# A change to a kernel

A Trainium2 kernel in Tile. Each change is traced through the code before it is run; then its result is given, and at the end why.

## The inputs

From the reference program:

~~~python
D_MODEL = 2048
BATCH = 1
SEQ = 256
DEPTH = 2
N_MIXERS = 2
N_ATTN_LAYERS = (DEPTH + N_MIXERS - 1) // N_MIXERS
N_RNN_LAYERS = DEPTH // N_MIXERS
GRID_W = 64
ROPE_THETA = 10000.0
HEAD_DIM = 128
N_Q_HEADS = D_MODEL // HEAD_DIM
N_KV_HEADS = 4
GQA_GROUP = N_Q_HEADS // N_KV_HEADS
Q_BLOCK = 128
ROPE_AXIS_DIM = HEAD_DIM // 2
ROPE_FREQS = ROPE_AXIS_DIM // 2
QKV_DIM = (N_Q_HEADS + 2 * N_KV_HEADS) * HEAD_DIM
D_RNN = D_MODEL
RNN_BLOCK_W = 256
RNN_BLOCKS = D_RNN // RNN_BLOCK_W
CONV_W = 4
CONV_LEFT = 2
CONV_RIGHT = CONV_W - 1 - CONV_LEFT
LRU_C = 8.0
D_FF = -(-8 * D_MODEL // (3 * 256)) * 256
EPS = 1e-6
kernel_name = "hybrid_axial_gqa_rglru_encoder"
_drawn_inputs = setup_inputs
def setup_inputs(seed: int = 0) -> dict:
    key = jax.random.key(seed)
    ks = jax.random.split(key, 24)
    f32 = jnp.float32
    def nrm(k, shape, fan_in):
        return jax.random.normal(k, shape, f32) * (fan_in ** -0.5)
    def small(k, shape, scale=0.01):
        return jax.random.normal(k, shape, f32) * scale
    u = jax.random.uniform(ks[15], (N_RNN_LAYERS, 2, D_RNN), f32, minval=0.9, maxval=0.999)
    s_lam = u ** (1.0 / LRU_C)
    rnn_lambda = jnp.log(s_lam) - jnp.log1p(-s_lam)
    return {
        "x": jax.random.normal(ks[0], (BATCH, SEQ, D_MODEL), f32),
        "norm_mix": 1.0 + small(ks[1], (DEPTH, D_MODEL), 0.02),
        "norm_ffn": 1.0 + small(ks[2], (DEPTH, D_MODEL), 0.02),
        "attn_w_qkv": nrm(ks[3], (N_ATTN_LAYERS, D_MODEL, QKV_DIM), D_MODEL),
        "attn_q_gain": 1.0 + small(ks[4], (N_ATTN_LAYERS, HEAD_DIM), 0.02),
        "attn_k_gain": 1.0 + small(ks[5], (N_ATTN_LAYERS, HEAD_DIM), 0.02),
        "attn_w_o": nrm(ks[6], (N_ATTN_LAYERS, N_Q_HEADS * HEAD_DIM, D_MODEL), N_Q_HEADS * HEAD_DIM),
        "rnn_w_in": nrm(ks[7], (N_RNN_LAYERS, D_MODEL, 2 * D_RNN), D_MODEL),
        "rnn_conv_w": nrm(ks[8], (N_RNN_LAYERS, CONV_W, D_RNN), CONV_W),
        "rnn_conv_b": small(ks[9], (N_RNN_LAYERS, D_RNN)),
        "rnn_w_a": nrm(ks[10], (N_RNN_LAYERS, 2, RNN_BLOCKS, RNN_BLOCK_W, RNN_BLOCK_W), RNN_BLOCK_W),
        "rnn_b_a": small(ks[11], (N_RNN_LAYERS, 2, D_RNN)),
        "rnn_w_i": nrm(ks[12], (N_RNN_LAYERS, 2, RNN_BLOCKS, RNN_BLOCK_W, RNN_BLOCK_W), RNN_BLOCK_W),
        "rnn_b_i": small(ks[13], (N_RNN_LAYERS, 2, D_RNN)),
        "rnn_lambda": rnn_lambda,
        "rnn_w_out": nrm(ks[14], (N_RNN_LAYERS, D_RNN, D_MODEL), D_RNN),
        "ffn_w_gate": nrm(ks[16], (DEPTH, D_MODEL, D_FF), D_MODEL),
        "ffn_w_up": nrm(ks[17], (DEPTH, D_MODEL, D_FF), D_MODEL),
        "ffn_w_down": nrm(ks[18], (DEPTH, D_FF, D_MODEL), D_FF),
    }
def setup_inputs(seed=0):
    import zlib
    import numpy as np
    out = dict(_drawn_inputs(seed))
    spreads = {}
    factors = {'norm_mix': 3.765,
     'norm_ffn': 2.669,
     'attn_q_gain': 8.0,
     'attn_k_gain': 8.0,
     'rnn_b_a': 44.938,
     'rnn_b_i': 32.626,
     'rnn_conv_b': 3.228}
    for name, (base, spread) in spreads.items():
        noise = np.random.default_rng([zlib.crc32(name.encode()), seed]).standard_normal(out[name].shape)
        drawn = base * np.exp(spread * noise) if base else spread * noise
        out[name] = __import__('jax').numpy.asarray(drawn.astype(out[name].dtype))
    for name, factor in factors.items():
        out[name] = (out[name] * factor).astype(out[name].dtype)
    return out
~~~

## The kernel

This version passes the check below.

~~~python
from contextlib import ExitStack
from functools import partial
import numpy as np
import concourse.bacc as bacc
import concourse.bass as bass
import concourse.tile as tile
from concourse import mybir
from concourse._compat import with_exitstack
from concourse.bass_utils import run_bass_kernel_spmd
F32 = mybir.dt.float32
F32R = mybir.dt.float32r
AF = mybir.ActivationFunctionType
ALU = mybir.AluOpType
AX = mybir.AxisListType
P = 128
S = 256
D = 2048
KT = D // P
NQ = 16
NKV = 4
GROUP = NQ // NKV
NBLK = 8
DFF = 5632
PARTS = [16, 14, 14]
HALF = 8
CHUNK = HALF * P
WIDE = 512
NW = D // WIDE
COMMON = {"nsq", "ssq", "nm", "nr", "rsq_s"}
EPS = 1e-6
LRU_C = 8.0
GRID_W = 64
WARM = 11
FIRST = 17
NORM = 9
TURN = 8
SPREAD = 22
KEYS = (24, 26, 30, 36)
VALUE = 21
USUAL = (17, 22, 17, 7)
LATE = ((10, 23, 15, 13), (5, 15, 17, 9))
GATE_BUFS = 4
WHEN = (18, 25, 32, 39, 42, 46, 50, 54, 58, 60, 62, 64, 66, 70, 74)
WHEN_LAST = (5, 9, 13, 17, 19, 20, 21, 24, 24, 25, 26, 27, 33, 39, 39)
PK = {}
_o = 0
for _n, _w in (
    ("norm_mix", 32), ("gains", 2), ("norm_ffn", 32), ("conv_w", 64), ("conv_b", 16),
    ("b_a", 32), ("b_i", 32), ("lam", 32),
):
    PK[_n] = _o
    _o += _w
PKW = _o
PK0 = 34
AXES = [64 * a + 32 * h + f for h in range(2) for a in range(2) for f in range(32)]
@with_exitstack
def trunk(ctx, tc, w, out):
    nc = tc.nc
    act, dve, pool, pe, sync = nc.scalar, nc.vector, nc.gpsimd, nc.tensor, nc.sync
    cst = ctx.enter_context(tc.tile_pool(name="cst", bufs=1))
    wp = ctx.enter_context(tc.tile_pool(name="wp", bufs=3))
    xp = ctx.enter_context(tc.tile_pool(name="xp", bufs=16))
    tp = ctx.enter_context(tc.tile_pool(name="tp", bufs=2))
    scope = [tp]
    ps_a = ctx.enter_context(tc.tile_pool(name="ps_a", bufs=4, space=bass.MemoryType.PSUM))
    ps_m = ctx.enter_context(tc.tile_pool(name="ps_m", bufs=4, space=bass.MemoryType.PSUM))
    uid = [0]
    def nm(s):
        uid[0] += 1
        return f"{s}_{uid[0]}"
    def tmp(tag, shape=(P, S), dt=F32, bufs=2):
        pl = tp if tag in COMMON else scope[-1]
        return pl.tile(list(shape), dt, tag=tag, name=nm(tag), bufs=bufs)
    newest = {}
    def follow(i, j):
        tc.add_manual_dep(
            i.ins, j.ins.name,
            mybir.DependencyInfo(mybir.DependencyClass.NoSync, mybir.DependencyReason.DATA),
            reason="order",
        )
    def load_half(src, pieces=1, then=None):
        raw = wp.tile([P, CHUNK], F32, tag="raw", name=nm("raw"), bufs=5)
        hi = wp.tile([P, CHUNK], F32R, tag="hi", name=nm("hi"), bufs=5)
        lo = wp.tile([P, CHUNK], F32R, tag="lo", name=nm("lo"), bufs=5)
        newest["load"] = sync.dma_start(out=raw.rearrange("p (a b) -> p a b", a=src.shape[1]), in_=src)
        for i in range(pieces):
            sl = slice(i * CHUNK // pieces, (i + 1) * CHUNK // pieces)
            if i == pieces - 1 and then:
                then()
            newest["cast"] = act.copy(hi[:, sl], raw[:, sl])
            dve.tensor_tensor(lo[:, sl], raw[:, sl], hi[:, sl].bitcast(F32), ALU.subtract)
        return hi, lo
    def halves(src):
        return [src[:, a : a + HALF, :] for a in range(0, KT, HALF)]
    def pairs(src):
        return [src[c] for c in range(src.shape[0])]
    def out_order(src):
        groups = [pairs(src[g]) for g in range(NW)]
        return groups[0][:-1] + groups[1][:-1] + groups[0][-1:] + groups[1][-1:] + sum(groups[2:], [])
    def ffn_order(l):
        at = np.cumsum([0] + PARTS) // 2
        units = [pairs(w[f"w_gu{l}"][i]) for i in range(at[-1])]
        seq = units[: at[1]]
        for p in range(len(PARTS)):
            more = units[at[p + 1] : at[p + 2]] if p + 1 < len(PARTS) else []
            seq += more[:1] + [pairs(w[f"w_down{l}_{p}"][g]) for g in range(NW)] + more[1:]
        return sum(seq, [])
    order = [w["w_k"][i] for i in range(2 * KT // 4)]
    order += sum((halves(w["w_qv"][h % 20]) for h in range(NQ, NQ + 20)), [])
    order += out_order(w["w_o"]) + ffn_order(0)
    for b in range(-1, NBLK):
        xin = range(2 * b + 2, 2 * b + 4) if b + 1 < NBLK else []
        yin = range(KT + 2 * b, KT + 2 * b + 2) if b >= 0 else []
        both = [halves(w["w_in"][c]) for c in (*xin, *yin)]
        order += sum(zip(*both), ()) if b < 0 else sum(both, [])
    order += out_order(w["w_out"]) + ffn_order(1)
    taken = [0]
    def half():
        n = taken[0]
        taken[0] += 1
        if n == 0:
            return load_half(order[n], 2, partial(load_x, 0, 4))
        if n < KT // 2 and n % 2 == 0:
            load_x(2 * n, 4)
        if n == KT // 2 - 2:
            load_tables()
        if n == KT // 2:
            follow(sync.dma_start(out=x_tm, in_=w["xt"]), newest["load"])
        if KT // 2 < n < KT // 2 + 3:
            token_squares(n - KT // 2 - 1)
        return load_half(order[n])
    def narrow():
        hi, lo = half()
        return [(hi[:, i * P : (i + 1) * P], lo[:, i * P : (i + 1) * P]) for i in range(HALF)]
    clock = [0]
    waiting = []
    def later(delay, fn):
        waiting.append((clock[0] + delay, fn))
    def step():
        clock[0] += 1
        due = [i for i, (t, _) in enumerate(waiting) if t <= clock[0]]
        if due:
            waiting.pop(due[0])[1]()
    def flush():
        while waiting:
            waiting.pop(0)[1]()
    def new_acc():
        return ps_a.tile([P, 2 * S], F32, tag="acc", name=nm("acc"))
    TURNED = ((0, 0), (0, 1), (1, 1), (1, 0))
    def blocks(acc, wt, xs, k0, total=KT):
        for i in range(0, len(wt), 2):
            last = k0 + i + 2 == total
            for n, (j, part) in enumerate(TURNED):
                k, w, stop = k0 + i + j, wt[i + j][part], last and n == 3
                if part:
                    pe.matmul(acc[:, S:], w, xs[k][:, :S], start=False, stop=stop)
                else:
                    pe.matmul(acc, w, xs[k], start=(k == 0), stop=stop)
                if n % 2:
                    step()
    def project(xs):
        acc = new_acc()
        for k0 in range(0, len(xs), HALF):
            blocks(acc, narrow(), xs, k0, len(xs))
        return acc
    def three(o, hi, lo, x, start, stop):
        pe.matmul(o, hi, x[:, :S], start=start, stop=False)
        pe.matmul(o, hi, x[:, S:], start=False, stop=False)
        pe.matmul(o, lo, x[:, :S], start=False, stop=stop)
    def project_sums(xs, n):
        banks = [new_acc() for _ in range(n)]
        for k0 in range(0, KT, HALF):
            for bank in banks:
                for k, (hi, lo) in enumerate(narrow(), k0):
                    three(bank[:, :S], hi, lo, xs[k], k == 0, k == KT - 1)
                    step()
        return [(bank[:, :S], bank[:, S:]) for bank in banks]
    def wide(accs, xs, k0, total):
        hi, lo = half()
        for j in range(CHUNK // WIDE):
            k = k0 + j
            wh, wl = (t[:, j * WIDE : (j + 1) * WIDE] for t in (hi, lo))
            for a in range(2):
                xh, xl = xs[k][:, a * P : (a + 1) * P], xs[k][:, S + a * P : S + (a + 1) * P]
                pe.matmul(accs[a], xh, wh, start=k == 0, stop=False)
                pe.matmul(accs[a], xl, wh, start=False, stop=False)
                step()
                pe.matmul(accs[a], xh, wl, start=False, stop=k == total - 1)
                step()
    def wide_project(xs, total):
        accs = [new_acc() for _ in range(2)]
        for k0 in range(0, total, 2):
            wide(accs, xs, k0, total)
        return accs
    def add_residual(g, accs, norm):
        for a in range(2):
            o = x_tm[:, a, g * WIDE : (g + 1) * WIDE]
            dve.tensor_tensor(o, o, accs[a], ALU.add)
        if norm is not None:
            norm.add(g)
    def output(xs, ready, norm, close):
        front = [[new_acc() for _ in range(2)] for _ in range(2)]
        for accs in front:
            for k0 in range(0, ready, 2):
                wide(accs, xs, k0, KT)
        flush()
        close()
        for g in range(NW):
            if g < 2:
                wide(front[g], xs, ready, KT)
            add_residual(g, front[g] if g < 2 else wide_project(xs, KT), norm)
        norm.finish()
    def evac(acc, tag):
        t = tmp(tag, bufs=3 if tag == "hy" else 2)
        act.copy(t, acc[:, S:])
        dve.tensor_tensor(t, acc[:, :S], t, ALU.add)
        return t
    def split(dst, src):
        dve.tensor_copy(dst[:, :S], src)
        dve.tensor_tensor(dst[:, S:], src, dst[:, :S].bitcast(F32), ALU.subtract)
    x_tm = cst.tile([P, 2, D], F32, tag="x", name="x")
    ident = cst.tile([P, P], F32, tag="ident", name="ident")
    pk = cst.tile([P, PKW], F32, tag="pk", name="pk")
    at = ctx.enter_context(ExitStack())
    ap = at.enter_context(tc.tile_pool(name="ap", bufs=2))
    scope.append(ap)
    xq = [ap.tile([P, 4, S], F32, tag=f"xq{k}", name=f"xq{k}", bufs=1) for k in range(KT // 4)]
    cn = ap.tile([P, 2 * S], F32, tag="cn", name="cn", bufs=1)
    ones = cst.tile([P, P], F32, tag="ones", name="ones")
    act.dma_start(out=pk[:, :PK0], in_=w["pk"][:, :PK0])
    pool.memset(ones, 1.0)
    idle = ps_m.tile([P, P], F32, tag="pm", name=nm("pm"))
    for i in range(WARM):
        pe.matmul(idle, ones, ones, start=True, stop=True)
    rope_c, rope_s = cn[:, :S], cn[:, S:]
    def col(name, i):
        o = PK[name] + i
        return pk[:, o : o + 1]
    class Norm:
        def __init__(self, gname, gofs):
            self.g = (gname, gofs)
            self.xs = []
            self.ss = tmp("ssq", (P, 2, NW))
        def scale(self, src):
            k = len(self.xs)
            g = col(self.g[0], self.g[1] + k)
            t = xp.tile([P, 2 * S], F32R, tag="xg", name=nm("xg"), bufs=16)
            act.activation(t[:, :S], src, AF.Copy, scale=g)
            dve.scalar_tensor_tensor(t[:, S:], src, g, t[:, :S].bitcast(F32), ALU.mult, ALU.subtract)
            self.xs.append(t)
        def square(self, g, a):
            sq = tmp("nsq", (P, WIDE))
            o = x_tm[:, a, g * WIDE : (g + 1) * WIDE]
            return act.activation(sq, o, AF.Square, accum_out=self.ss[:, a, g : g + 1])
        def add(self, g):
            later(TURN, partial(self.turn, g))
            for a in range(2):
                self.square(g, a)
        def turn(self, g):
            for i in range(2):
                pst = ps_m.tile([P, 2, S], F32, tag="pm", name=nm("pm"))
                for j in range(2):
                    c = g * WIDE + (2 * i + j) * P
                    for a in range(2):
                        pe.transpose(pst[:, j, a * P : (a + 1) * P], x_tm[:, a, c : c + P], ident)
                for j in range(2):
                    self.scale(pst[:, j, :])
        def mean(self):
            ms = tmp("nm", (P, 2))
            dve.tensor_reduce(ms, self.ss, AX.X, ALU.add)
            return ms
        def finish(self):
            ms = self.mean()
            dve.tensor_scalar(ms, ms, 1.0 / D, EPS, ALU.mult, ALU.add)
            self.r = rsqrt(ms, "nr")
        def spread(self):
            dg, pst = tmp("dg", bufs=1), ps_m.tile([P, 2 * S], F32, tag="pm", name=nm("pm"))
            for a in range(2):
                sl = slice(a * P, a * P + P)
                dve.tensor_scalar(dg[:, sl], ident, self.r[:, a : a + 1], None, ALU.mult)
                pe.matmul(pst[:, sl], ones, dg[:, sl], start=True, stop=True)
            self.row = tmp("row", bufs=1)
            act.copy(self.row, pst[:, :S])
    def rsqrt(v, tag):
        shape = v.shape
        r = tmp(tag, shape)
        t = tmp("rsq_t" if shape[1] == S else "rsq_s", shape)
        table_act(t, v, AF.Ln)
        table_act(r, t, AF.Exp, scale=-0.5)
        dve.tensor_tensor(t, v, r, ALU.mult)
        dve.scalar_tensor_tensor(t, t, -0.5, r, ALU.mult, ALU.mult)
        dve.scalar_tensor_tensor(r, t, 1.5, r, ALU.add, ALU.mult)
        return r
    prev = [None]
    def table_op(i):
        if prev[0] is not None:
            follow(i, prev[0])
        prev[0] = i
    def table_act(*a, **k):
        table_op(act.activation(*a, **k))
    def ln_exp_tables():
        table_op(act.preload_act_table_set("natural_log_exp_and_others"))
    ln_exp_tables()
    n0 = Norm("norm_mix", 0)
    def load_x(k0, n):
        a = k0 % 4
        sync.dma_start(out=xq[k0 // 4][:, a : a + n, :], in_=w["x"][:, k0 : k0 + n, :])
        for k in range(n):
            n0.scale(xq[k0 // 4][:, a + k, :])
    eb = ap.tile([P, S], F32, tag="eb", name="eb", bufs=1)
    ebt = ap.tile([P, 2], F32, tag="ebt", name="ebt", bufs=1)
    gq = ap.tile([P, 1], F32, tag="gq", name="gq", bufs=1)
    rope = []
    r_t = []
    def token_squares(a):
        for g in range(NW):
            follow(n0.square(g, a), newest["cast"])
    def load_tables():
        sync.dma_start(out=cn, in_=w["cn"][:, : 2 * S])
        sync.dma_start(out=ident, in_=w["cn"][:, 2 * S :])
        dve.tensor_scalar(gq, col("gains", 0), float(P) ** -0.5, None, ALU.mult)
        tabs = [ap.tile([P, S], F32, tag=f"rope{k}", name=f"rope{k}", bufs=1) for k in range(2)]
        for t, src in zip(tabs, (rope_c, rope_s)):
            act.activation(t, src, AF.Copy, scale=gq)
        for src in (rope_c, rope_s):
            act.activation(src, src, AF.Copy, scale=col("gains", 1))
        rope.extend([tabs, (rope_c, rope_s)])
    def first_rms():
        ms = n0.mean()
        dve.tensor_scalar(ebt, ms, EPS / D, EPS * EPS, ALU.mult, ALU.add)
        dg = eb
        for a in range(2):
            dve.tensor_scalar(dg[:, a * P : (a + 1) * P], ident, ebt[:, a : a + 1], None, ALU.mult)
        dve.tensor_scalar(ms, ms, 1.0 / D, EPS, ALU.mult, ALU.add)
        r_t.append(rsqrt(ms, "rt0"))
        keys_values()
        pst = ps_m.tile([P, 2 * S], F32, tag="pm", name=nm("pm"))
        for a in range(2):
            sl = slice(a * P, a * P + P)
            pe.matmul(pst[:, sl], ones, dg[:, sl], start=True, stop=True)
        act.copy(eb, pst[:, :S])
    k_acc = [new_acc() for _ in range(NKV)]
    for i in range(2 * KT // 4):
        wt = narrow()
        for j in range(2):
            blocks(k_acc[2 * (i % 2) + j], wt[4 * j : 4 * j + 4], n0.xs, 4 * (i // 2))
    later(FIRST, first_rms)
    def rope_sum(y, tabs, dst, eng=pool):
        c, s = tabs
        b = tmp("hb")
        for i in range(2):
            j = 1 - i
            eng.tensor_tensor(b[64 * j : 64 * j + 64], y[64 * i : 64 * i + 64], s[64 * i : 64 * i + 64], ALU.mult)
        eng.tensor_tensor(dst, y, c, ALU.mult)
        eng.tensor_tensor(dst, dst, b, ALU.add)
    def key(h, acc):
        y = evac(acc, "hy")
        sq = tmp("hsq" if h < 2 else "hq")
        act.activation(sq, y, AF.Square)
        pair = tmp("pr", (P, 2, S)) if h % 2 == 0 else None
        kf.extend([pair[:, i, :] for i in range(2)] if pair is not None else [])
        rope_sum(y, rope[1], kf[h], dve if h < 2 else pool)
        def stage():
            pst = ps_m.tile([P, 2 * S], F32, tag="pm", name=nm("pm"))
            pe.matmul(pst[:, :S], ones, sq, start=True, stop=True)
            v = tmp("fg")
            dve.scalar_tensor_tensor(v, pst[:, :S], 1.0 / P, eb, ALU.mult, ALU.add)
            dve.tensor_tensor(kf[h], kf[h], rsqrt(v, "fu"), ALU.mult)
            split(kT[h], kf[h])
        later(KEYS[h], stage)
    kf = []
    kT, vt = [], []
    def keys_values():
        kv = [ap.tile([P, 2, 2 * S], F32R, tag=f"xq{k}", name=f"kv{k}", bufs=1) for k in range(KT // 4)]
        kT.extend(kv[h // 2][:, h % 2, :] for h in range(NKV))
        vt.extend(kv[2 + h // 2][:, h % 2, :].rearrange("p (a b d) -> p a b d", a=2, b=2) for h in range(NKV))
    for h in range(NKV):
        key(h, k_acc[h])
    def value(h, acc):
        t = evac(acc, "hy")
        def stage():
            pst = ps_m.tile([P, 2 * S], F32, tag="pm", name=nm("pm"))
            for a in range(2):
                pe.transpose(pst[:, a * P : (a + 1) * P], t[:, a * P : (a + 1) * P], ident)
            for a in range(2):
                src, r = pst[:, a * P : (a + 1) * P], r_t[0][:, a : a + 1]
                act.activation(vt[h][:, 0, a, :], src, AF.Copy, scale=r)
                dve.scalar_tensor_tensor(vt[h][:, 1, a, :], src, r, vt[h][:, 0, a, :].bitcast(F32), ALU.mult, ALU.subtract)
        later(VALUE, stage)
    for h in range(NKV):
        value(h, project(n0.xs))
    sync.dma_start(out=pk[:, PK0:], in_=w["pk"][:, PK0:])
    def attend(h, acc, dst):
        late = h >= NQ - 1
        eng = dve if late else pool
        d_sum, d_sc, d_turn, d_val = LATE[h - NQ] if h >= NQ - 2 else USUAL
        g = h // GROUP
        y = evac(acc, "hy")
        q = tmp("hq")
        rope_sum(y, rope[0], q, eng)
        qs = tmp("qs", (P, 2 * S), F32R)
        split(qs, q)
        ms = tmp("ms", (P, 2))
        def sums():
            yt = ps_m.tile([P, 2, P], F32, tag="pm", name=nm("pm"))
            for a in range(2):
                pe.transpose(yt[:, a, :], y[:, a * P : (a + 1) * P], ident)
            for a in range(2):
                act.activation(yt[:, a, :], yt[:, a, :], AF.Square, accum_out=ms[:, a : a + 1])
        def scores():
            sc = ps_m.tile([P, 2, S], F32, tag="pm", name=nm("pm"))
            for a in range(2):
                three(sc[:, a, :], qs[:, a * P : (a + 1) * P], qs[:, S + a * P : S + (a + 1) * P], kT[g], True, True)
            v = tmp("hv2", (P, 2))
            dve.scalar_tensor_tensor(v, ms, 1.0 / P, ebt, ALU.mult, ALU.add)
            f = rsqrt(v, "hf2")
            mx = tmp("mx", (P, 2))
            dve.tensor_reduce(mx, sc, AX.X, ALU.max, negate=True)
            dve.tensor_tensor(mx, mx, f, ALU.mult)
            pr = tmp("pr", (P, 2, S))
            sm = tmp("sm", (P, 2))
            for a in range(2):
                o = slice(a, a + 1)
                table_act(pr[:, a, :], sc[:, a, :], AF.Exp, bias=mx[:, o], scale=f[:, o], accum_out=sm[:, o])
            rs = tmp("rs", (P, 2))
            dve.reciprocal(rs, sm)
            for a in range(2):
                eng.tensor_scalar(pr[:, a, :], pr[:, a, :], rs[:, a : a + 1], 1.0, ALU.mult, ALU.mult)
            def turn():
                pt = ps_m.tile([P, 2, S], F32, tag="pm", name=nm("pm"))
                for b in range(2):
                    for a in range(2):
                        pe.transpose(pt[:, b, a * P : (a + 1) * P], pr[:, a, b * P : (b + 1) * P], ident)
                pT = [tmp(f"pT{b}", (P, 2 * S), F32R) for b in range(2)]
                for b in range(2):
                    act.copy(pT[b][:, :S], pt[:, b, :])
                    dve.tensor_tensor(pT[b][:, S:], pt[:, b, :], pT[b][:, :S].bitcast(F32), ALU.subtract)
                def values():
                    po = ps_m.tile([P, 2 * S], F32, tag="pm", name=nm("pm"))
                    for b in range(2):
                        three(po[:, :S], vt[g][:, 0, b, :], vt[g][:, 1, b, :], pT[b], b == 0, b == 1)
                    split(dst, po[:, :S])
                later(d_val, values)
            later(d_turn, turn)
        later(d_sum, sums)
        later(d_sc, scores)
    def act_pair():
        return xp.tile([P, 2, 2 * S], F32R, tag="act", name=nm("act"), bufs=9)
    def act_tiles(n):
        return [t[:, i, :] for t in [act_pair() for _ in range(n // 2)] for i in range(2)]
    o_t = act_tiles(NQ)
    for h in range(NQ):
        attend(h, project(n0.xs), o_t[h])
    cs = cst.tile([P, 32], F32, tag="cs", name="cs")
    ncs = cst.tile([P, 32], F32, tag="ncs", name="ncs")
    def decay_constants():
        lam = pk[:, PK["lam"] : PK["lam"] + 32]
        e, s, s2, q = (tmp(f"lr{i}", (P, 32), bufs=1) for i in range(4))
        dve.tensor_scalar(s, lam, -1.0, None, ALU.mult)
        dve.tensor_tensor(e, lam, s, ALU.max)
        table_act(e, e, AF.Exp, scale=-1.0)
        dve.tensor_scalar(s2, e, 2.0, None, ALU.add)
        dve.reciprocal(s2, s2)
        dve.tensor_tensor(e, e, s2, ALU.mult)
        dve.tensor_tensor(s2, e, e, ALU.mult)
        dve.tensor_scalar(q, s2, 2.0 / 15.0, 2.0 / 13.0, ALU.mult, ALU.add)
        for d in (11, 9, 7, 5, 3, 1):
            dve.tensor_tensor(q, q, s2, ALU.mult)
            dve.tensor_scalar(q, q, 2.0 / d, None, ALU.add)
        dve.tensor_tensor(q, q, e, ALU.mult)
        dve.scalar_tensor_tensor(q, s, 0.0, q, ALU.max, ALU.add)
        dve.tensor_scalar(cs, q, LRU_C, None, ALU.mult)
        dve.tensor_scalar(ncs, q, -LRU_C, None, ALU.mult)
    def end_attention():
        decay_constants()
        at.close()
        scope.pop()
    nf = Norm("norm_ffn", 0)
    output(o_t, KT - 2, nf, end_attention)
    def ffn(norm, nxt):
        ft = ExitStack()
        scope.append(ft.enter_context(tc.tile_pool(name="fp", bufs=2)))
        def unit():
            accs = wide_project(norm.xs, KT)
            h, t = tmp("fh", (P, 2, S)), act_pair()
            for a in range(2):
                r = norm.r[:, a : a + 1]
                sg = tmp("fs")
                table_act(sg, accs[a][:, :S], AF.Silu, scale=r)
                dve.scalar_tensor_tensor(h[:, a, :], accs[a][:, S:], r, sg, ALU.mult, ALU.mult)
            def turn():
                pst = ps_m.tile([P, 2, S], F32, tag="pm", name=nm("pm"))
                for j in range(2):
                    for a in range(2):
                        pe.transpose(pst[:, j, a * P : (a + 1) * P], h[:, a, j * P : (j + 1) * P], ident)
                act.copy(t[:, :, :S], pst)
                dve.tensor_tensor(t[:, :, S:], pst, t[:, :, :S].bitcast(F32), ALU.subtract)
            later(TURN, turn)
            return [t[:, 0, :], t[:, 1, :]]
        hid = sum((unit() for _ in range(PARTS[0] // 2)), [])
        for p in range(len(PARTS)):
            last = p == len(PARTS) - 1
            cur = hid
            hid = [] if last else unit()
            for g in range(NW):
                add_residual(g, wide_project(cur, PARTS[p]), nxt if last else None)
                if last and nxt is None:
                    sl = slice(g * WIDE, (g + 1) * WIDE)
                    for a in range(2):
                        sync.dma_start(out=out[:, a, sl], in_=x_tm[:, a, sl])
            if not last:
                hid += sum((unit() for _ in range(PARTS[p + 1] // 2 - 1)), [])
        if nxt is not None:
            nxt.finish()
        scope.pop()
        ft.close()
    nr = Norm("norm_mix", KT)
    ffn(nf, nr)
    rt = ctx.enter_context(ExitStack())
    scope.append(rt.enter_context(tc.tile_pool(name="rp", bufs=2)))
    later(SPREAD, nr.spread)
    def conv_branch(ct, bank):
        acc, run = bank
        b = tmp("cb", (P, S + 4))
        pool.memset(b[:, 0:2], 0.0)
        pool.memset(b[:, S + 2 : S + 4], 0.0)
        dve.tensor_tensor(b[:, 2 : S + 2], acc, nr.row, ALU.mult)
        xc = tmp("xc", bufs=4)
        act.activation(run, b[:, 0:S], AF.Identity, bias=col("conv_b", ct), scale=col("conv_w", ct))
        for k in range(1, 4):
            o = xc if k == 3 else run
            dve.scalar_tensor_tensor(o, b[:, k : k + S], col("conv_w", KT * k + ct), run, ALU.mult, ALU.add)
        xs = tmp("xs", (P, 2 * S), F32R, bufs=4)
        split(xs, xc)
        return xc, xs
    def gelu_branch(ct):
        acc, y = project_sums(nr.xs, 1)[0]
        if ct >= KT - 2:
            y = tmp("gl")
        dve.tensor_tensor(y, acc, nr.row, ALU.mult)
        return y
    gate_w = {}
    def load_gates(n):
        if n >= 4 * NBLK:
            return
        b, g = divmod(n, 4)
        lo = tmp("glo", (P, 4, P), F32R, bufs=GATE_BUFS)
        hi = tmp("ghi", (P, 4, P), F32R, bufs=GATE_BUFS)
        raw = tmp("graw", (P, 4, P), bufs=2)
        sync.dma_start(out=raw, in_=w["w_gates"][b, :, 4 * g : 4 * g + 4, :])
        act.copy(hi, raw)
        pool.tensor_tensor(lo, raw, hi[:].bitcast(F32), ALU.subtract)
        gate_w[n] = hi, lo
    class Block:
        def __init__(self, b):
            self.b = b
            self.eng = pool if b < NBLK - 1 else dve
            self.xcs, self.ys = [], []
            self.gate, self.th, self.hs = {}, {}, {}
        def gelu(self):
            for y in self.ys:
                table_act(y, y, AF.Gelu_apprx_tanh)
        def gates(self, g):
            b = self.b
            hi, lo = gate_w.pop(4 * b + g)
            pst = ps_m.tile([P, 2 * S], F32, tag="pm", name=nm("pm"))
            for j in range(2):
                o = pst[:, j * S : (j + 1) * S]
                for k in range(2):
                    m = 2 * k + j
                    x = self.xcs[k][1]
                    three(o, hi[:, m, :], lo[:, m, :], x, k == 0, k == 1)
            load_gates(4 * b + g + GATE_BUFS)
            for j in range(2):
                bias = col("b_a" if g < 2 else "b_i", (g % 2) * KT + 2 * b + j)
                sg = tmp(f"sg{g}")
                table_act(sg, pst[:, j * S : (j + 1) * S], AF.Sigmoid, bias=bias)
                if g >= 2:
                    pool.tensor_tensor(sg, sg, self.xcs[j][0], ALU.mult)
                else:
                    self.th[g, j] = pst[:, j * S : (j + 1) * S]
                    c = g * KT + 2 * b + j
                    table_act(self.th[g, j], sg, AF.Tanh, scale=cs[:, c : c + 1])
                self.gate[g, j] = sg
        def decay(self, d, j):
            a, th, c = self.gate[d, j], self.th[d, j], d * KT + 2 * self.b + j
            table_act(a, a, AF.Exp, scale=ncs[:, c : c + 1])
            q = tmp("sq", bufs=4)
            act.activation(q, a, AF.Square)
            dve.scalar_tensor_tensor(th, q, 1.0, th, ALU.add, ALU.mult)
        def scan(self, d, j):
            a, th = self.gate[d, j], self.th[d, j]
            table_act(th, th, AF.Sqrt)
            dve.tensor_tensor(th, th, self.gate[2 + d, j], ALU.mult)
            h = tmp("h", bufs=4)
            if d == 0:
                dve.tensor_tensor_scan(h, a, th, 0.0, ALU.mult, ALU.add)
            else:
                dve.tensor_tensor_scan(h[:, ::-1], a[:, ::-1], th[:, ::-1], 0.0, ALU.mult, ALU.add)
                self.eng.tensor_tensor(self.hs[j], self.hs[j], h, ALU.add)
            self.hs.setdefault(j, h)
        def finish(self, j):
            y = self.ys[j]
            dve.tensor_tensor(y, self.hs[j], y, ALU.mult)
            split(g_t[2 * self.b + j], y)
    g_t = act_tiles(KT)
    units = [(d, j) for j in range(2) for d in range(2)]
    blk = nxt = None
    for b in range(-1, NBLK):
        blk, nxt = nxt, Block(b + 1) if b + 1 < NBLK else None
        if blk:
            work = [partial(blk.gates, g) for g in range(4)]
            work += [partial(blk.decay, *u) for u in units]
            work += [partial(blk.scan, *u) for u in units]
            work += [blk.gelu] + [partial(blk.finish, j) for j in range(2)]
            when = WHEN if nxt else WHEN_LAST
            for t, fn in zip(when, work):
                later(t, fn)
        if nxt:
            banks = [] if blk else project_sums(nr.xs, 2)
            nxt.xcs = [
                conv_branch(2 * b + 2 + i, banks[i] if banks else project_sums(nr.xs, 1)[0]) for i in range(2)
            ]
            if not blk:
                for g in range(GATE_BUFS):
                    load_gates(g)
        if blk:
            blk.ys = [gelu_branch(2 * b + i) for i in range(2)]
    def end_recurrence():
        rt.close()
        scope.pop()
    nf = Norm("norm_ffn", KT)
    output(g_t, KT - 2, nf, end_recurrence)
    ffn(nf, None)
def _tiles(a):
    k, n = a.shape
    return np.ascontiguousarray(a.reshape(k // P, P, n // P, P).transpose(2, 1, 0, 3))
def _wide(a):
    k, n = a.shape
    return np.ascontiguousarray(a.reshape(k // (2 * P), 2, P, n // WIDE, WIDE).transpose(3, 0, 2, 1, 4))
def _feat(a):
    return a.reshape(-1, P).T
def _consts():
    f = np.float32
    nf = P // 4
    freqs = f(10000.0) ** (-np.arange(nf, dtype=f) / f(nf))
    p = np.array(AXES)
    t = np.arange(S)
    axis, half, fr = p // 64, (p % 64) // 32, freqs[p % 32]
    pos = np.where(axis[:, None] == 0, (t // GRID_W)[None, :], (t % GRID_W)[None, :]).astype(f)
    ang = pos * fr[:, None]
    sgn = np.where(half == 0, f(1.0), f(-1.0))[:, None]
    eye = np.eye(P, dtype=f)
    return np.ascontiguousarray(np.concatenate([np.cos(ang), np.sin(ang) * sgn, eye], 1).astype(f))
def kernel(**inp):
    inp = {k: np.asarray(v) for k, v in inp.items()}
    pk = np.concatenate(
        [
            _feat(inp["norm_mix"]), np.stack([inp["attn_q_gain"][0], inp["attn_k_gain"][0]], 1)[AXES],
            _feat(inp["norm_ffn"]), _feat(inp["rnn_conv_w"][0]),
            _feat(inp["rnn_conv_b"][0]), _feat(inp["rnn_b_a"][0]), _feat(inp["rnn_b_i"][0]),
            _feat(inp["rnn_lambda"][0]),
        ],
        1,
    )
    w_qkv = inp["attn_w_qkv"][0]
    heads = np.arange((NQ + NKV) * P).reshape(-1, P)[:, AXES].reshape(-1)
    w_qk, w_v = w_qkv[:, heads], w_qkv[:, (NQ + NKV) * P :]
    w_k = w_qk[:, NQ * P :].reshape(4, 4, P, 2, 2, P).transpose(0, 3, 2, 4, 1, 5)
    w_k = np.ascontiguousarray(w_k).reshape(8, P, HALF, P)
    arr = {
        "x": np.ascontiguousarray(inp["x"][0].reshape(S, KT, P).transpose(2, 1, 0)),
        "xt": np.ascontiguousarray(inp["x"][0].reshape(2, P, D).transpose(1, 0, 2)),
        "pk": np.ascontiguousarray(pk),
        "cn": _consts(),
        "w_qv": _tiles(np.concatenate([w_qk[:, : NQ * P], w_v], 1)),
        "w_k": w_k,
        "w_o": _wide(inp["attn_w_o"][0]),
        "w_in": _tiles(inp["rnn_w_in"][0]),
        "w_out": _wide(inp["rnn_w_out"][0]),
    }
    gates = np.concatenate([inp["rnn_w_a"][0], inp["rnn_w_i"][0]], 0)
    gates = gates.reshape(4, NBLK, 2, P, 2, P).transpose(1, 3, 0, 2, 4, 5)
    arr["w_gates"] = np.ascontiguousarray(gates).reshape(NBLK, P, 16, P)
    for l in range(2):
        both = np.stack([inp[f"ffn_w_{m}"][l].reshape(D, -1, S) for m in ("gate", "up")], 2)
        arr[f"w_gu{l}"] = _wide(both.reshape(D, -1))
        r0 = 0
        for p, n in enumerate(PARTS):
            arr[f"w_down{l}_{p}"] = _wide(inp["ffn_w_down"][l][r0 * P : (r0 + n) * P])
            r0 += n
    nc = bacc.Bacc("TRN2", target_bir_lowering=False, num_devices=1)
    w = {n: nc.dram_tensor(f"in_{n}_dram", a.shape, F32, kind="ExternalInput").ap() for n, a in arr.items()}
    out = nc.dram_tensor("out_0_dram", (P, 2, D), F32, kind="ExternalOutput").ap()
    with tile.TileContext(nc, schedule_with_timeline_sim=True) as tc:
        with tc.manual_schedule(engines={mybir.EngineType.PE}):
            trunk(tc, w, out)
    r = run_bass_kernel_spmd(nc, [{f"in_{n}_dram": a for n, a in arr.items()}], core_ids=[0])
    got = np.asarray(r.results[0]["out_0_dram"])
    return np.ascontiguousarray(got.transpose(1, 0, 2)).reshape(1, S, D)
~~~

## The check

Each version is built for the chip and then run in the instruction-level simulator with its race detector on. The run must end, and the outputs must be finite and agree with the reference within bounds. A version can fail by a data race, a semaphore race, a deadlock, NaN or inf, wrong values, a read of memory that it has not written, or a refusal by the build. The simulator fills memory that was never written with NaN and refuses most reads of bytes that still belong to an earlier tile. Tile gives a tile its slot at its first write; tiles of one tag take their slots in the order in which the code first writes them, while other ready work may be reordered; a deadlock over slots is found when the kernel is built. The race detector takes semaphore waits and drains, with what follows from them, as order. Queue order serves between TensorE's matmuls and transposes, except in the row-tile case below; on another engine it does not order a compute instruction's write after an earlier compute instruction's read, whatever the distance. It also counts as data races, when nothing orders them, two engines on one PSUM bank and 32-partition quadrant, reads included; two matmuls from different row tiles of one tiling mode into one bank and quadrant; and two Pool instructions in which different Q7 cores both read or both write the same 16 partitions, the cores being counted from each operand's start partition. A wait on an engine's compute instruction covers its earlier compute instructions. Most reads of SBUF or PSUM bytes last written under another tensor's name are refused, padding included.

## Change 1, to the kernel above

~~~diff
--- before.py
+++ after.py
@@ -31,14 +31,16 @@
 LRU_C = 8.0
 GRID_W = 64
 WARM = 11
-FIRST = 17
+FIRST = 26
+ONES = 12
 NORM = 9
 TURN = 8
 SPREAD = 22
-KEYS = (24, 26, 30, 36)
-VALUE = 21
-USUAL = (17, 22, 17, 7)
-LATE = ((10, 23, 15, 13), (5, 15, 17, 9))
+ROTATE = (6, 10, 14, 18)
+KEYS = (42, 45, 48, 51)
+VALUE = 30
+USUAL = (17, 22, 17, 8, 9)
+LATE = ((10, 23, 15, 13, 9), (5, 15, 17, 9, 5))
 GATE_BUFS = 4
 WHEN = (18, 25, 32, 39, 42, 46, 50, 54, 58, 60, 62, 64, 66, 70, 74)
 WHEN_LAST = (5, 9, 13, 17, 19, 20, 21, 24, 24, 25, 26, 27, 33, 39, 39)
@@ -124,11 +126,12 @@
             load_x(2 * n, 4)
         if n == KT // 2 - 2:
             load_tables()
-        if n == KT // 2:
+        got = load_half(order[n])
+        if n == KT // 2 + 1:
             follow(sync.dma_start(out=x_tm, in_=w["xt"]), newest["load"])
-        if KT // 2 < n < KT // 2 + 3:
-            token_squares(n - KT // 2 - 1)
-        return load_half(order[n])
+        if n in (KT // 2 + 2, KT // 2 + 3):
+            token_squares(n - KT // 2 - 2)
+        return got
     def narrow():
         hi, lo = half()
         return [(hi[:, i * P : (i + 1) * P], lo[:, i * P : (i + 1) * P]) for i in range(HALF)]
@@ -211,7 +214,7 @@
             add_residual(g, front[g] if g < 2 else wide_project(xs, KT), norm)
         norm.finish()
     def evac(acc, tag):
-        t = tmp(tag, bufs=3 if tag == "hy" else 2)
+        t = tmp(tag, bufs=4)
         act.copy(t, acc[:, S:])
         dve.tensor_tensor(t, acc[:, :S], t, ALU.add)
         return t
@@ -312,9 +315,9 @@
     gq = ap.tile([P, 1], F32, tag="gq", name="gq", bufs=1)
     rope = []
     r_t = []
-    def token_squares(a):
-        for g in range(NW):
-            follow(n0.square(g, a), newest["cast"])
+    def token_squares(g):
+        for i in range(NW):
+            follow(n0.square(2 * g + i // 2, i % 2), newest["cast"])
     def load_tables():
         sync.dma_start(out=cn, in_=w["cn"][:, : 2 * S])
         sync.dma_start(out=ident, in_=w["cn"][:, 2 * S :])
@@ -334,11 +337,13 @@
         dve.tensor_scalar(ms, ms, 1.0 / D, EPS, ALU.mult, ALU.add)
         r_t.append(rsqrt(ms, "rt0"))
         keys_values()
-        pst = ps_m.tile([P, 2 * S], F32, tag="pm", name=nm("pm"))
-        for a in range(2):
-            sl = slice(a * P, a * P + P)
-            pe.matmul(pst[:, sl], ones, dg[:, sl], start=True, stop=True)
-        act.copy(eb, pst[:, :S])
+        def over_tokens():
+            pst = ps_m.tile([P, 2 * S], F32, tag="pm", name=nm("pm"))
+            for a in range(2):
+                sl = slice(a * P, a * P + P)
+                pe.matmul(pst[:, sl], ones, dg[:, sl], start=True, stop=True)
+            act.copy(eb, pst[:, :S])
+        later(ONES, over_tokens)
     k_acc = [new_acc() for _ in range(NKV)]
     for i in range(2 * KT // 4):
         wt = narrow()
@@ -356,10 +361,11 @@
     def key(h, acc):
         y = evac(acc, "hy")
         sq = tmp("hsq" if h < 2 else "hq")
-        act.activation(sq, y, AF.Square)
         pair = tmp("pr", (P, 2, S)) if h % 2 == 0 else None
         kf.extend([pair[:, i, :] for i in range(2)] if pair is not None else [])
-        rope_sum(y, rope[1], kf[h], dve if h < 2 else pool)
+        def rotate():
+            act.activation(sq, y, AF.Square)
+            rope_sum(y, rope[1], kf[h], dve)
         def stage():
             pst = ps_m.tile([P, 2 * S], F32, tag="pm", name=nm("pm"))
             pe.matmul(pst[:, :S], ones, sq, start=True, stop=True)
@@ -367,6 +373,7 @@
             dve.scalar_tensor_tensor(v, pst[:, :S], 1.0 / P, eb, ALU.mult, ALU.add)
             dve.tensor_tensor(kf[h], kf[h], rsqrt(v, "fu"), ALU.mult)
             split(kT[h], kf[h])
+        later(ROTATE[h], rotate)
         later(KEYS[h], stage)
     kf = []
     kT, vt = [], []
@@ -393,13 +400,12 @@
     def attend(h, acc, dst):
         late = h >= NQ - 1
         eng = dve if late else pool
-        d_sum, d_sc, d_turn, d_val = LATE[h - NQ] if h >= NQ - 2 else USUAL
+        d_sum, d_sc, d_turn, d_val, d_split = LATE[h - NQ] if h >= NQ - 2 else USUAL
         g = h // GROUP
         y = evac(acc, "hy")
         q = tmp("hq")
         rope_sum(y, rope[0], q, eng)
         qs = tmp("qs", (P, 2 * S), F32R)
-        split(qs, q)
         ms = tmp("ms", (P, 2))
         def sums():
             yt = ps_m.tile([P, 2, P], F32, tag="pm", name=nm("pm"))
@@ -431,17 +437,17 @@
                 for b in range(2):
                     for a in range(2):
                         pe.transpose(pt[:, b, a * P : (a + 1) * P], pr[:, a, b * P : (b + 1) * P], ident)
-                pT = [tmp(f"pT{b}", (P, 2 * S), F32R) for b in range(2)]
-                for b in range(2):
-                    act.copy(pT[b][:, :S], pt[:, b, :])
-                    dve.tensor_tensor(pT[b][:, S:], pt[:, b, :], pT[b][:, :S].bitcast(F32), ALU.subtract)
+                pT = tmp("pT", (P, 2, 2 * S), F32R)
+                act.copy(pT[:, :, :S], pt)
+                dve.tensor_tensor(pT[:, :, S:], pt, pT[:, :, :S].bitcast(F32), ALU.subtract)
                 def values():
                     po = ps_m.tile([P, 2 * S], F32, tag="pm", name=nm("pm"))
                     for b in range(2):
-                        three(po[:, :S], vt[g][:, 0, b, :], vt[g][:, 1, b, :], pT[b], b == 0, b == 1)
+                        three(po[:, :S], vt[g][:, 0, b, :], vt[g][:, 1, b, :], pT[:, b, :], b == 0, b == 1)
                     split(dst, po[:, :S])
                 later(d_val, values)
             later(d_turn, turn)
+        later(d_split, partial(split, qs, q))
         later(d_sum, sums)
         later(d_sc, scores)
     def act_pair():
@@ -488,14 +494,15 @@
                 sg = tmp("fs")
                 table_act(sg, accs[a][:, :S], AF.Silu, scale=r)
                 dve.scalar_tensor_tensor(h[:, a, :], accs[a][:, S:], r, sg, ALU.mult, ALU.mult)
-            def turn():
-                pst = ps_m.tile([P, 2, S], F32, tag="pm", name=nm("pm"))
-                for j in range(2):
-                    for a in range(2):
-                        pe.transpose(pst[:, j, a * P : (a + 1) * P], h[:, a, j * P : (j + 1) * P], ident)
-                act.copy(t[:, :, :S], pst)
-                dve.tensor_tensor(t[:, :, S:], pst, t[:, :, :S].bitcast(F32), ALU.subtract)
-            later(TURN, turn)
+            turned, ht = tmp("ft", (P, 2, S)), tmp("ht", (P, 2, S))
+            dve.transpose(turned, h)
+            for i in range(4):
+                of = turned[32 * i : 32 * i + 32].rearrange("p a (k j c) -> p k a j c", k=2, j=4)
+                for j in range(4):
+                    to = ht[32 * j : 32 * j + 32].rearrange("p k (a i c) -> p k a i c", a=2, i=4)
+                    act.copy(to[:, :, :, i, :], of[:, :, :, j, :])
+            act.copy(t[:, :, :S], ht)
+            dve.tensor_tensor(t[:, :, S:], ht, t[:, :, :S].bitcast(F32), ALU.subtract)
             return [t[:, 0, :], t[:, 1, :]]
         hid = sum((unit() for _ in range(PARTS[0] // 2)), [])
         for p in range(len(PARTS)):
~~~

### Trace

1. The diff, hunk by hunk.
   - Constants: `FIRST` 26, new `ONES` 12 and `ROTATE`, new `KEYS` and `VALUE`; `USUAL` and `LATE` gain a fifth entry.
   - `half`: loads order[n] first; the `x_tm` DMA moves to n = 9, `token_squares` to n = 10 and 11.
   - `evac`: tag `hy` gets 4 slots.
   - `token_squares`: iterates two column groups times both token halves.
   - `first_rms`: the ones matmul and `act.copy(eb, ...)` move into `over_tokens`.
   - `key`: the square and the rope move into `rotate`, all on DVE.
   - `attend`: `split(qs, q)` is delayed by `d_split`; tags `pT0`/`pT1` become one `pT` of (P, 2, 2S).
   - `ffn.unit`: PE transposes and their `pm` bank go; `dve.transpose` into `ft`, 16 ACT copies into `ht`, then the split from `ht`.

2. Clock. In `blocks`, each pair of weights makes two steps. A key half is two calls of four weights: 8 steps. Eight halves bring the clock to 64. `later(FIRST, first_rms)` falls due at 90. The four keys are queued at 64: rotates at 70, 74, 78, 82, stages at 106, 109, 112, 115. A projected head takes 16 steps: value 0 is evacuated at 80, then 96, 112, 128; stages at 110, 126, 142, 158. `over_tokens` is queued at 90, due at 102. No two coincide here, so `step`, which pops one, delays nothing.

3. Are all squares written before `self.ss` is reduced? Value 0 takes n = 8 at clock 64 and n = 9 at 72; value 1 takes n = 10 at 80 and n = 11 at 88. `token_squares(0)` covers (g,a) = (0,0), (0,1), (1,0), (1,1); `token_squares(1)` covers g = 2 and 3. All eight columns of `ssq` are written in code by 88; `n0.mean()` is at 90. The margin is two steps, but it holds. `x_tm` is loaded at 72, before the squares. `ident` came at n = 6.

4. Can the new `follow` edges close a cycle? The `x_tm` DMA follows load 9 on the sync queue. The squares follow the casts of halves 10 and 11 on ACT. Those casts need `hi` slots (5) last held by halves 5 and 6, whose matmuls lie before clock 64. Nothing there waits for `first_rms`. No cycle.

5. `eb`. `dg = eb` is written at 90, read by the matmul at 102 and overwritten by `act.copy(eb, pst[:, :S])` there. The first key stage, at 106, reads `eb` after that in code. Tile makes the write wait for the matmul reads, because `pst` depends on both of them. `ebt` is written at 90 and first read by scores at 166. `kT` and `vt` are filled at 90, before the stages at 106 and 110.

6. Slots with delayed readers.
   - `hy`: four keys hold four slots at 64. Value 0 asks for a fifth at 80; key 0's y was read by `rotate` at 70, already in code. Value 1 at 96 needs key 1 (74). `attend` 0 at 144 needs value 0's slot (110), `attend` 3 at 192 value 3's (158), and `attend` 4 at 208 `attend` 0's y, read by `sums` at 161. With three slots the fourth key's evacuation would have blocked; four are exactly enough.
   - `hq`: keys 2 and 3 write theirs at 78 and 82, read at 112 and 115; `attend` 0 writes q at 144. Later q is read at most 9 steps on, with a new one every 16.
   - `pr`: pair 0 is first written at 70, pair 1 at 78; scores of head 0 first writes `pr` at 166, after the stages at 106 to 109.
   - `xq` tags: `kv` is first written at 106 or later, after the `n0.scale` reads.
   Every request's release precedes it in code, so no cycle of slots appears.

7. `rotate` on DVE: the products read `y` and `s` at the same start partition, so the two SBUF inputs share a quadrant, as the Trainium skill asks on its VectorE page. For h = 2, 3 the move from Pool only drops Pool work.

8. Does `split(qs, q)` precede `scores`? Within a head it is appended first and due first: 9 against 22, for head 14 9 against 23, for head 15 5 against 15. `step` takes the first due entry in list order, so it can never be overtaken. At head 15 split and sums are both due at 389: split pops, then sums at 390. At 391 scores of head 14 pops before turn of head 13, which takes 392; values of head 13 follow at about 400. `output` starts at 384 and reaches k = 12 at 432, so `o_t[13]` is written in code by then; heads 14 and 15 finish before the front's 112 steps end, and `flush` covers the rest.

9. `pT`: `act.copy(pT[:, :, :S], pt)` fills the high parts for b = 0, 1, the DVE subtract the low parts. `pT[:, b, :]` then has the old layout. `pt` is one bank of 2 KiB; the DVE read follows ACT through the `pT` data, so the two do not meet in that bank.

10. Space while `ap` is open.
    - `cst`: 16384 + 512 + 992 + 512 + 256 = 18656.
    - `wp`: 15 × 4096 = 61440.
    - `xp`: 32768 + 36864 = 69632.
    - `tp`: 4096 + 256 = 4352.
    - `ap`: xq 16384, cn 2048, eb 1024, ebt and gq 64, rope 2048, hy 4096, hsq 2048, hq 2048, pr 4096, hb, fg, fu and rsq_t 8192, qs 4096, pT 8192, small tags 448, `lr` 512: 55296.
    The sum is 209376 against about 212992 by the Trainium skill's SBUF page; 3616 remain. `pT` takes what `pT0` and `pT1` took; only `hy` grew, by 1024. `fp` grows by 8 KiB to 14 KiB, at a time when `ap` is closed.

11. FFN transpose, by hand. `dve.transpose(turned, h)` works on 32×32 blocks (the Trainium skill's three transpose paths), SBUF to SBUF with both sizes divisible by 32. So turned[32i+p, a, k, j, c] = h[32i+c, a, 128k+32j+p]. The copy writes ht[32j+p, k, 128a+32i+c] from it. That is feature 128k+32j+p of token 128a+32i+c, which is what the PE version left in `pst[:, k, a*P + token]`. Trial i = 0, j = 0 copies the diagonal block; i = 1, j = 2 moves partitions 32–63 to 64–95; i = 3, j = 3 ends at 96–127. Sixteen copies cover 4 quadrants × 4 token groups × (k, a), hence all of `ht`.

12. Legality there. `to[:, :, :, i, :]` has free dims k (256), a (128), c (1); `of[:, :, :, j, :]` has k (128), a (256), c. Three free dims fit a 4-D pattern; partitions come from dim 0 alone, starting at 0, 32, 64, 96. ACT takes one input, so input and output quadrants may differ without the VectorE quadrant concern. Is a 3-D fp32 operand accepted by `dve.transpose`? The Trainium skill does not say; its free run is a contiguous 512 elements, so a flat reading is the block reading used above.

13. Does writing `t` earlier hurt the `act` slots? Part 0 holds 8 pairs, the first unit of part 1 takes the ninth; the remaining six come after part 0's down matmuls in PE order. Unit 2 of layer 0 needs an `o_t` pair, whose matmuls lie in the earlier `output`. No pending FFN closure remains when `ft.close()` runs; `Norm.turn` takes new tiles only from `xp` and `ps_m`.

14. Weighing. Order, slots, space and index arithmetic all close. The riskiest new access is `dve.transpose(turned, h)` with the 16 cross-quadrant copies; `to[:, :, :, i, :]` against `of[:, :, :, j, :]` closes the values, and only the builder's acceptance of the 3-D form is unseen. A pass is expected.

Verdict before the run: it passes the check (chance of passing: 83 in 100).

### Result

The version passed the check. It also gave the right result on a Trainium2 chip.

## Why change 1 passed

A near version read memory that it had not written, or went out of bounds:

~~~text
RuntimeError: Attempt to read data for sbuf tensor ssq_2_102 (id: 15) accessed memory that's partially uninitialized
~~~

From that version to this one:

~~~diff
--- before.py
+++ after.py
@@ -32,6 +32,6 @@
 GRID_W = 64
 WARM = 11
-FIRST = 20
-ONES = 18
+FIRST = 26
+ONES = 12
 NORM = 9
 TURN = 8
@@ -130,5 +130,5 @@
         if n == KT // 2 + 1:
             follow(sync.dma_start(out=x_tm, in_=w["xt"]), newest["load"])
-        if KT // 2 + 2 <= n < KT // 2 + 6:
+        if n in (KT // 2 + 2, KT // 2 + 3):
             token_squares(n - KT // 2 - 2)
         return got
@@ -317,6 +317,6 @@
     r_t = []
     def token_squares(g):
-        for a in range(2):
-            follow(n0.square(g, a), newest["cast"])
+        for i in range(NW):
+            follow(n0.square(2 * g + i // 2, i % 2), newest["cast"])
     def load_tables():
         sync.dma_start(out=cn, in_=w["cn"][:, : 2 * S])
~~~

The easiest place to break was the sum of squares. `first_rms` calls `n0.mean()`, which reduces all eight columns of `ssq`, and a reader depends only on writes already traced in the code.

`later(FIRST, first_rms)` is queued at clock 64, so `FIRST = 26` makes it due at 90. Halves n = 10 and 11 are taken at clocks 80 and 88. With `if n in (KT // 2 + 2, KT // 2 + 3)` and the body `n0.square(2 * g + i // 2, i % 2)`, each call writes four columns: g = 0 and 1 at 80, g = 2 and 3 at 88. All eight precede the reduce, the last four by two steps.

The near version had `FIRST = 20`, due at 84, and `token_squares` for n = 10 to 13, two columns each at 80, 88, 96 and 104. At 84 only two of the eight columns existed. That fits the message on `ssq_2`: the second name drawn, after the `idle` bank's, is that of `n0`'s sum, and it is "partially uninitialized". The rule, that a read needs earlier traced writes, is how Tile tracks dependencies; the refusal is the message's. `ONES = 12` keeps `over_tokens` at 102, as 20 + 18 did from 64, ahead of the first key stage at 106.

The trace in hindsight. The forecast was right. Step 3 decided it: eight columns "by 88; `n0.mean()` is at 90", the margin that the near version lacked. One clause of step 5 is false, without effect: `ebt` is not first read by scores at 166, since `first_rms` itself reads it at 90, as the scalar of the `dve.tensor_scalar` that fills `dg`; its write stands before both reads. Step 1's "all on DVE" holds for the rope only: the square in `rotate` is `act.activation`, on ACT. Recounted and upheld: the clocks of step 2, the head order in step 8, the 209376 bytes of step 10 and the block mapping of step 11.

Two statements rest on less than the code shows. Step 6's claim that three `hy` slots "would have blocked" is not run and shows a wait, not a proven deadlock, since key 0's `rotate` needs only its own `y` and tables. Step 12 left the builder's acceptance of the three-dimensional `dve.transpose` open; the result settles that, and the chip run its values too.

To carry over. When a change moves partial writes or a delayed reader in a step-counted schedule, count the clock of every write against the reader's due clock, and check that all columns it reduces have been written by then.
